# A change to a kernel

A Trainium2 kernel in raw Bass. Each change is traced through the code before it is run; then its result is given, and at the end why.

## The inputs

From the reference program:

~~~python
D_MODEL = 1024
BATCH = 1
SEQ = 512
DEPTH = 4
N_MIXERS = 3
EXPAND = 2
D_INNER = EXPAND * D_MODEL
POOL_WINDOWS = (2, 4, 8, 16)
N_POOL_GROUPS = len(POOL_WINDOWS)
POOL_GROUP = D_INNER // N_POOL_GROUPS
CONV_WIDTH = 3
N_HEADS = 16
QK_NOPE_DIM = 128
QK_ROPE_DIM = 64
V_HEAD_DIM = D_INNER // N_HEADS
Q_LORA_RANK = 384
KV_LORA_RANK = 256
MLA_IN_DIM = Q_LORA_RANK + KV_LORA_RANK + QK_ROPE_DIM + D_INNER
ATTN_SCALE = (QK_NOPE_DIM + QK_ROPE_DIM) ** -0.5
ROPE_BASE = 10000.0
Q_BLOCK = 128
NORM_EPS = 1e-6
MAX_POS_OFFSET = 1024
N_POOL = (DEPTH + 2) // 3
N_CONV = (DEPTH + 1) // 3
N_MLA = DEPTH // 3
DEPTH_2 = 1
HEAD_DIM = 64
SWA_HEADS = 4
SWA_KV_HEADS = 2
SWA_WINDOW = 128
SWA_BLOCK = 128
MOBA_HEADS = 4
MOBA_BLOCK = 256
MOBA_TOPK = 3
MOBA_QCHUNK = 64
DN_HEADS = 4
DN_HEAD_DIM = 128
DN_CONV = 4
DN_CHUNK = 64
D_FF = 2816
FFN_CONV = 3
NEG_INF = -1e30
SWA_Q = SWA_HEADS * HEAD_DIM
SWA_KV = SWA_KV_HEADS * HEAD_DIM
MOBA_W = MOBA_HEADS * HEAD_DIM
def setup_inputs(seed=0):
    out = dict(first_inputs(seed))
    for name, value in second_inputs(seed + 1).items():
        if name != "x":
            out[name + "_2"] = value
    return out
def setup_inputs(seed=0):
    import zlib
    import numpy as np
    out = dict(_drawn_inputs(seed))
    spreads = {}
    factors = {'mla_norm': 8.0,
     'mla_q_norm': 8.0,
     'mla_kv_norm': 8.0,
     'swa_sinks_2': 64.0,
     'ffn_conv_b_2': 3.436}
    for name, (base, spread) in spreads.items():
        noise = np.random.default_rng([zlib.crc32(name.encode()), seed]).standard_normal(out[name].shape)
        drawn = base * np.exp(spread * noise) if base else spread * noise
        out[name] = __import__('jax').numpy.asarray(drawn.astype(out[name].dtype))
    for name, factor in factors.items():
        out[name] = (out[name] * factor).astype(out[name].dtype)
    return out
~~~

## The kernel

This version passes the check below. Parts that the changes do not touch are left out, as marked.

~~~python
import concourse.bass as bass
import concourse.mybir as mybir
from contextlib import ExitStack
F32 = mybir.dt.float32
F32R = mybir.dt.float32r
I32 = mybir.dt.int32
ALU = mybir.AluOpType
ACT = mybir.ActivationFunctionType
AX = mybir.AxisListType
P = 128
S = 512
D = 1024
DI = 2048
DT = D // P
IT = DI // P
FF = 2816
FT = FF // P
# ... lines 18 to 38 left out
for _name, _n in (("pool_norm0", DT), ("pool_norm1", DT), ("conv_norm", DT), ("mla_norm", DT), ("final_norm", DT),
                  ("mix_pre", DT), ("mix_post", DT), ("ffn_pre", DT), ("ffn_post", DT),
                  ("pool_scale0", IT), ("pool_scale1", IT), ("conv_w", CONV * IT), ("q_norm", 3), ("kv_norm", 2),
                  ("ffn_conv_w", CONV * 2 * FT), ("ffn_conv_b", 2 * FT), ("dn_conv", 4 * 12), ("dn_norm", 1),
# ... lines 43 to 128 left out
        pe.append(("t", k))
        act.append(("pc", k))
    def valued(k):
        if k >= 0:
            pe.append(("pv", k))
            act.append(("mc", k))
    for c in range(1, CHUNKS):
        a, b = 2 * c, 2 * c + 1
        pe += [("s", a), ("nv", c), ("s", b)]
        act += [("ex", a)]
        turned(a - 2)
        pe += [("o", c)] + ([("su", c)] if c < CHUNKS - 1 else [])
        act += [("oc", c)] + ([("osq", c // 2)] if c % 2 else []) + [("ex", b)]
        valued(a - 3)
        turned(b - 2)
        valued(b - 3)
        dve += [("rs", a - 1), ("vn", c), ("mx", a), ("mx", b)] + ([("st", c)] if c < CHUNKS - 1 else []) + [("rs", a)]
    pe += [("ns", 0), ("ns", 1)]
    act += [("nl", 0), ("nl", 1)]
    turned(PAIRS - 2)
    pe += [("ns", 2)]
    act += [("nl", 2)]
    valued(PAIRS - 3)
    turned(PAIRS - 1)
    pe += [("ns", 3)]
    act += [("nl", 3)]
    valued(PAIRS - 2)
    act += each("nr")
    valued(PAIRS - 1)
    dve += [("rs", PAIRS - 1), "scaled"] + each("on")
    return pe, dve, act
class Rolled:
    def __init__(self, eng, times, pers):
        self.times, self.pers, self.loop = times, pers, eng.Fori(0, times)
    def __enter__(self):
        i = self.loop.__enter__()
        for c, per in self.pers.items():
            c.enter(i, per)
        return i
    def __exit__(self, *a):
        self.loop.__exit__(*a)
        if a[0] is None:
            for c in self.pers:
                c.leave(self.times)
def x_updates(phases):
    return sum(p in ("final", "mixer", "ffn") for p in phases)
def n_units(phases):
    per = {"pool0": 2 * IT + 2 * IT + IT + 4 * DT, "conv": 8 * IT + 4 * DT, "mla": 2 * 22 + UP_UNITS + 4 * DT,
           "final": 0, "mixer": 2 * 27 + 2 * DT, "ffn": 2 * 2 * FT + 6 * DT}
    per["pool1"] = per["pool0"]
    return sum(per[p] for p in phases) + RING
def program(nc, x_in, stream, params_in, consts_in, consts2_in, pos_in, out, phases):
    ctx = ExitStack()
    with ctx:
        def sb(name, shape, dt=F32, on=ctx):
            return on.enter_context(nc.sbuf_tensor(name, shape, dt))
        def sem(name):
            return ctx.enter_context(nc.semaphore(name))
        params = sb("params_sb", [P, NPARAMS])
        consts = sb("consts_sb", [P, NCONSTS])
        ones = sb("ones", [P, P])
        small = sb("small", [P, 16])
        gain_both = sb("gain_both", [P, DT])
        warm = sb("warm", [P, 1])
        x = sb("x_res", [P, DT, S])
        late = ExitStack()
        x_mat = sb("x_mat", [P, 4, 4, CHUNK], F32, late)
        y_mat = sb("y_mat", [P, 4, 4, CHUNK], F32, late)
        e_mat = sb("e_mat", [P, 4, 4, CHUNK], F32, late)
        eg = sb("eg", [P, 4, 4, P], F32, late)
        sb("behind_eg", [P, 4, 4, CHUNK], F32, late)
        v_tok = sb("v_tok", [P, 4, 3, P], F32, late)
        late.close()
        late = ExitStack()
        probs = sb("probs", [P, 3, 2, S], F32, late)
        osq = sb("osq", [P, 2, 4, P], F32, late)
        probs_t = sb("probs_t", [P, 2, 2, S], F32, late)
        late.close()
        late = ExitStack()
        v_heads = sb("v_heads", [P, 2, 4, S], F32, late)
# ... lines 209 to 216 stand in the diff
        stat_over = ExitStack()
        bias_b = sb("bias_b", [P, 4, S], F32, stat_over)
        stat_over.close()
        rstd = sb("rstd", [P, S])
        std = sb("std", [P, S])
        sq = sb("sq", [P, 2, S])
        ssum = sb("ssum", [P, S])
        cs = sb("cs", [P, S])
        ssum_gain = cs
# ... lines 226 to 233 stand in the diff
        z4 = sb("z4", [P, 4, S], F32, zone)
        zone.close()
        zone = ExitStack()
        cb = sb("cb", [P, S], F32, zone)
        hb = sb("hb", [P, S], F32, zone)
        qpad = sb("qpad", [P, 2 + S], F32, zone)
        yb = sb("yb", [P, S], F32, zone)
        zb = sb("zb", [P, S], F32, zone)
        zone.close()
        zone = ExitStack()
        gpad = sb("gpad", [P, 2, 2 + S], F32, zone)
        yg = sb("yg", [P, 2, S], F32, zone)
        y = sb("y", [P, DT, S], F32, zone)
        zone.close()
        spare.close()
        over = ExitStack()
        lat = sb("lat", [P, 5, S], F32, over)
        pos_i = sb("pos_i", [P, S], I32, over)
        turns_i = sb("turns_i", [P, S], I32, over)
        turns = sb("turns", [P, S], F32, over)
        angle = sb("angle", [P, 2, S], F32, over)
        tk = sb("tk", [P, S], F32, over)
        rlat = sb("rlat", [P, S], F32, over)
        sum_kv = sb("sum_kv", [P, S], F32, over)
        std_kv = sb("std_kv", [P, S], F32, over)
        sb("low_parts", [P, IT - 14, S], F32, over)
        lat_h = sb("lat_h", [P, 5, S], F32R, over)
        k_rot = sb("k_rot", [P, S], F32, over)
        zs = sb("zs", [P, IT, S], F32, over)
        lat_l = sb("lat_l", [P, 5, S], F32R, over)
        q_sin = sb("q_sin", [P, S], F32, over)
        qn = sb("qn", [P, 2, 2, S], F32, over)
        kn = sb("kn", [P, 2, 2, S], F32, over)
        qr = sb("qr", [P, 2, S], F32, over)
        sn = sb("sn", [P, S], F32, over)
        og = sb("og", [P, 2, S], F32, over)
        over.close()
        over = ExitStack()
        mixed = sb("mixed", [P, DT, S], F32, over)
        kb, decay = mixed[:, 0:4, :], mixed[:, 4:8, :]
        zc = sb("zc", [P, 4, S], F32, over)
        qf = sb("qf", [P, 4, S], F32, over)
        a_q = sb("a_q", [P, 2, S], F32, over)
        raw = sb("raw", [P, S], F32, over)
        rows = sb("rows", [P, S], F32, over)
        a_kv = sb("a_kv", [P, 2, S], F32, over)
        b_v = sb("b_v", [P, 2, S], F32, over)
        reset = sb("reset", [P, S], F32, over)
        cy = sb("cy", [P, 2, S], F32, over)
        kf = sb("kf", [P, 4, S], F32, over)
        vf = sb("vf", [P, 4, S], F32, over)
        b_q = sb("b_q", [P, 2, S], F32, over)
        b_k = sb("b_k", [P, 2, S], F32, over)
        xt = sb("xt", [P, 4, 4, CHUNK], F32, over)
        sb("behind_xt", [P, 4, 4, CHUNK], F32, over)
        squares_over = ExitStack()
        squares8 = sb("squares8", [P, 8, S], F32, squares_over)
        squares_over.close()
        vbeta = sb("vbeta", [P, 4, 4, P], F32, over)
        kdec = sb("kdec", [P, 4, 4, P], F32, over)
        state = sb("state", [P, 4, P], F32, over)
        vnew = sb("vnew", [P, S], F32, over)
        consts2 = sb("consts2_sb", [P, NCONSTS2], F32, over)
        cpad = sb("cpad", [P, 4 + S], F32, over)
        cols = sb("cols", [P, 4, 68], F32, over)
        ceg = sb("ceg", [P, 4, 4], F32, over)
        cbe = sb("cbe", [P, 4, 4], F32, over)
        ckd = sb("ckd", [P, 4, 4], F32, over)
        absy = std
        bias_a = cy.rearrange("p a (h k) -> p (a h) k", k=2 * P)
        egl = sb("egl", [P, 4, 8], F32, over)
        soft = sb("soft", [P, 2, 3, 2], F32, over)
        nega = sb("nega", [P, 1], F32, over)
        less_sinks = sb("less_sinks", [P, 4], F32, over)
        over.close()
        proj = ctx.enter_context(nc.psum_tensor("proj", [P, BANKS, S], F32))
        aux = ctx.enter_context(nc.psum_tensor("aux", [P, 4, S], F32))
        loaded = [sem("loaded0"), sem("loaded1")]
        norm_loaded = sem("norm_loaded")
        consts_loaded = sem("consts_loaded")
# ... lines 314 to 328 left out
        ah_done = sem("ah_done")
# ... lines 330 to 349 left out
        og_done = sem("og_done")
# ... lines 351 to 510 left out
        def _(pe):
# ... lines 512 to 536 left out
            def of_x(k):
                return xh[:, k, :], xl[:, k, :]
            def of_act(k):
                return act_h[:, k, :], act_l[:, k, :]
            def of_mixed(k):
                return act_h[:, OUT_ORDER[k], :], act_l[:, OUT_ORDER[k], :]
# ... lines 543 to 579 left out
            def latent_attention():
# ... lines 581 to 673 left out
                def out_blocks(first, n):
                    o, slot = proj[:, tile.n % BANKS, :], unit.n % RING
                    for b in range(first, first + n):
# ... lines 677 to 681 left out
                        pe.matmul(o, w_hi[:, slot, cols], act_h[:, b, :], start=(b == 0), stop=False)
                        pe.matmul(o, w_hi[:, slot, cols], act_l[:, b, :], start=False, stop=False)
                        mm = pe.matmul(o, w_lo[:, slot, cols], act_h[:, b, :], start=False, stop=(b == IT - 1))
# ... lines 685 to 1026 left out
            for n, ph in enumerate(phases):
                if ph.startswith("pool"):
                    project_in(IT)
                    with Rolled(pe, 4, {unit: 12, tile: 8}) as g:
                        for t in range(4):
                            products(tile.n % BANKS, 8, of_x)
                        for t in range(4):
                            products(tile.n % BANKS, 4, lambda c: (act_h[:, g * 4 + (4 + c), :], act_l[:, g * 4 + (4 + c), :]),
# ... lines 1035 to 1048 left out
                if ph == "ffn":
                    project_in(2 * FT)
                    project_out(FT, 6, al.n)
                    al.up(FT)
# ... lines 1053 to 1058 left out
        def _(act):
# ... lines 1060 to 1084 left out
            def operand_hi(f, gain, twice=False):
                act.activation(xh[:, f, :], x[:, f, :], ACT.Identity,
# ... lines 1087 to 1140 left out
            def operand(slot, wait, value):
                act.wait_ge(wait, value)
                act.activation(act_h[:, slot, :], prod[:, :], ACT.Copy).then_inc(ah_done, 1)
            def latent_attention():
# ... lines 1145 to 1194 left out
                def heads_hi(p):
                    for h in range(2):
                        act.wait_ge(og_done, 2 * p + h + 1)
                        act.activation(act_h[:, 2 * p + h, :], og[:, h, :], ACT.Copy).then_inc(ah_done, 1)
# ... lines 1199 to 1230 left out
            def hybrid_mixer():
# ... lines 1232 to 1365 left out
                def hi_of_mixed(k):
                    act.activation(act_h[:, k, :], mixed[:, k, :], ACT.Copy).then_inc(ah_done, 1)
# ... lines 1368 to 1424 left out
            for n, ph in enumerate(phases):
# ... lines 1426 to 1466 left out
                if ph == "ffn":
                    def gated(f, ahead_of_gate=2, ahead_of_product=2):
                        his(ahead_of_gate)
                        for t, at in enumerate((f, f + FT)):
# ... lines 1471 to 1480 left out
                    with Rolled(act, FT // 2 - 2, {unit: 8, tile: 4, gates: 2, silus: 2, prods: 2}) as i:
                        for t in range(2):
                            gated(i * 2 + (2 + t))
                    gated(FT - 2)
                    gated(FT - 1, 0, 0)
                    out_tiles_of_y(6)
        @block.vector
        def _(dve):
# ... lines 1489 to 1510 left out
            def operand_lo(f, gain, twice=False):
                dve.wait_ge(xh_done, hs.up())
                dve.scalar_tensor_tensor(xl[:, f, :], x[:, f, :], gain_both[:, bass.ds(f, 1)] if twice else par(gain, f),
                                         xh[:, f, :].bitcast(F32), ALU.mult, ALU.subtract).then_inc(xl_done, 1)
# ... lines 1515 to 1582 left out
            def rest(slot):
                als.up()
                dve.wait_ge(ah_done, als.now())
                dve.tensor_tensor(act_l[:, slot, :], prod[:, :], act_h[:, slot, :].bitcast(F32),
# ... lines 1587 to 1601 left out
            def latent_attention():
# ... lines 1603 to 1681 left out
                def heads_lo(p):
                    for h in range(2):
                        als.up()
                        dve.wait_ge(ah_done, als.now())
                        dve.tensor_tensor(act_l[:, 2 * p + h, :], og[:, h, :], act_h[:, 2 * p + h, :].bitcast(F32),
# ... lines 1687 to 1724 left out
            def hybrid_mixer():
# ... lines 1726 to 1864 left out
                def lo_of_mixed(k):
                    als.up()
                    dve.wait_ge(ah_done, als.now())
                    dve.tensor_tensor(act_l[:, k, :], mixed[:, k, :], act_h[:, k, :].bitcast(F32),
# ... lines 1869 to 1931 left out
            for n, ph in enumerate(phases):
# ... lines 1933 to 1986 left out
                if ph == "ffn":
                    link(dve.memset(gpad[:, :, 0:2], 0.0))
                    def other_taps(t, f):
                        dve.wait_ge(tap_done, taps.up())
                        link(dve.scalar_tensor_tensor(yg[:, t, :], gpad[:, t, 1:1 + S], par("ffn_conv_w", f + 2 * FT),
                                                      yg[:, t, :], ALU.mult, ALU.add))
                        return dve.scalar_tensor_tensor(yg[:, t, :], gpad[:, t, 2:2 + S],
                                                        par("ffn_conv_w", f + 4 * FT), yg[:, t, :], ALU.mult, ALU.add)
                    taps = Count()
                    with Rolled(dve, FT // 2, {unit: 8, tile: 4, gates: 2, silus: 2, prods: 2, als: 2, step: 6, taps: 4}) as i:
                        for t in range(2):
# ... lines 1998 to 2004 left out
                            link(other_taps(1, f + FT))
# ... lines 2006 to 2016 left out
def weight_blocks(a, phase):
# ... lines 2018 to 2098 left out
    if phase == "ffn":
        for f in range(FT):
# ... lines 2101 to 2173 left out
~~~

## The check

Each version is built for the chip and then run in the instruction-level simulator with its race detector on. The run must end, and the outputs must be finite and agree with the reference within bounds. A version can fail by a data race, a semaphore race, a deadlock, NaN or inf, wrong values, a read of memory that it has not written, or a refusal by the build. The simulator fills memory that was never written with NaN and refuses most reads of bytes that still belong to an earlier tile.

## Change 1, to the kernel above

~~~diff
--- before.py
+++ after.py
@@ -209,8 +209,10 @@
         pr = sb("pr", [P, 2, 2, S], F32, late)
         pt = sb("pt", [P, 2, 2, S], F32, late)
         late.close()
-        xh = sb("xh", [P, DT, S], F32R)
-        xl = sb("xl", [P, DT, S], F32R)
+        xh = sb("xh", [P, DT, S + 1], F32R)[:, :, 0:S]
+        sb("behind_xh", [P, 8])
+        xl = sb("xl", [P, DT, S + 1], F32R)[:, :, 0:S]
+        sb("behind_xl", [P, 8])
         w_stage = sb("w_stage", [P, RING, S])
         w_hi = sb("w_hi", [P, RING, S], F32R)
         w_lo = sb("w_lo", [P, RING, S], F32R)
@@ -226,8 +228,8 @@
         prod = sb("prod", [P, S])
         r_final = prod
         spare = ExitStack()
-        act_l = sb("act_l", [P, FT, S], F32R, spare)
-        act_h = sb("act_h", [P, FT, S], F32R, spare)
+        act_l = sb("act_l", [P, FT * S + 4], F32R, spare)[:, 4:].rearrange("p (a b) -> p a b", b=S)
+        act_h = sb("act_h", [P, FT * S + 4], F32R, spare)[:, 4:].rearrange("p (a b) -> p a b", b=S)
         zone = ExitStack()
         upad = sb("upad", [P, 2, PAD + S], F32, zone)
         wsum = sb("wsum", [P, S], F32, zone)
~~~

### Trace

1. The hunks, in diff order.
 - `xh` and `xl`: rows grow from 512 to 513 F32R elements and are viewed through `[:, :, 0:S]`. Each is followed by an 8-element filler, `behind_xh` or `behind_xl`.
 - `act_l` and `act_h`, inside `spare`: each is allocated flat at FT*S + 4 = 22*512 + 4 = 11268 elements, viewed from element 4 on, and rearranged to [P, 22, 512].
 - No semaphore, PSUM bank or instruction changes.

2. Is the new `xh` view legal? Row k starts at element 513*k, so row 1 starts 2052 bytes in and row 7 at 14364 bytes. The Trainium skill's SBUF page asks only for a start at a multiple of the element size, 4 bytes here, and all of these are. Each printed use takes one row: `xh[:, k, :]` in `of_x`, `xh[:, f, :]` in `operand_hi`, and `xh[:, f, :].bitcast(F32)` in `operand_lo`. One row is 512 contiguous elements and never touches the pad element, so the pad is not read there. Growth is 32 + 32 bytes per buffer, 128 in all, and the total cannot be formed from the printed lines. This hunk closes.

3. Are the `act_l` and `act_h` views well formed? 11268 - 4 = 11264 = 22*512, so the rearrange divides evenly. The start is 16 bytes in, which is aligned. Partitions still come from dim 0. The shape seen by users is unchanged.

4. Where do the rows now lie against other tensors? `spare.close()` frees the region, and both `over` stacks restart at its base. Let the base be element 0.
 - Before: `act_l[k]` is at 512k and `act_h[k]` at 512*(22+k).
 - After: `act_l[k]` is at 512k + 4. `act_h` is allocated at 11272, so `act_h[k]` is at 512*(22+k) + 12.
 - The `zone` tensors follow `act_h` and simply move by 16 elements, clear of both. The pool, conv and ffn zones therefore stay disjoint from the operands.

5. The first `over` stack, in units of 512: lat 0–4, pos_i 5, turns_i 6, turns 7, angle 8–9, tk 10, rlat 11, sum_kv 12, std_kv 13, low_parts 14–15, lat_h 16–20, k_rot 21, zs 22–37, lat_l 38–42. These tensors did not move. Formerly `act_h[k]` lay exactly on `zs[k]`; now it covers `zs[k]` columns 12–511 and `zs[k+1]` columns 0–11.

6. Does that hurt latent attention? `heads_hi(p)` waits `og_done, 2 * p + h + 1` and writes `act_h[:, 2 * p + h, :]`.
 - Trip p=0, h=0: wait for 1, then write `act_h[0]`, damaging `zs[1]` columns 0–7 and on to 11. At h=1 the wait is for 2, and `zs[2]` is damaged.
 - Middle, p=3, h=1: `act_h[7]` damages `zs[8]`.
 - Last, p=7, h=1: `act_h[15]` enters `lat_l[0]` columns 0–11.
 The reader of `zs` is left out. If row k+1 is still to be read for the next head, it is overwritten early. A one-head wait protects the old exact overlay, not a neighbour. `act_l[15]` likewise enters `lat_h` columns 0–3. This is a strong suspicion, but the deciding reads are not printed.

7. The second `over` stack: `mixed` is at 0–7, so `act_l[k]` lay exactly on `mixed[k]`. The printed lo step is `dve.tensor_tensor(act_l[:, k, :], mixed[:, k, :], act_h[:, k, :].bitcast(F32)`, which was an exact in-place subtraction. Now `act_l[k]` covers `mixed[k]` columns 4–511 and `mixed[k+1]` columns 0–3.
 - k=0: the write lands in `mixed[1]` columns 0–3.
 - k=3: in `mixed[4]`.
 - k=7: in `zc` columns 0–3.
 If k+1 is processed after k, its operand is already damaged in four tokens.

8. Does anything order that spill against the other reader? ScalarE runs `act.activation(act_h[:, k, :], mixed[:, k, :], ACT.Copy).then_inc(ah_done, 1)`. VectorE waits only for `ah_done` at its own count, `als.now()`. At lo(0) that covers hi(0), not hi(1). So the write of `mixed[1]` columns 0–3 and the hi(1) read of them are on two engines, and no printed wait lies between them. The architecture page of the Trainium skill says engines synchronise only through semaphores. The call order is left out, but a one-behind pairing leaves exactly this pair unordered.

9. `act_h[0..7]` in that stack spans 22–29 plus 12 elements, over b_v, reset, cy and kf. The spill stays inside kf, already overlaid by row 7, so this place adds no fault.

10. Ranking: the displaced overlays break two in-place handovers. ScalarE's `act_h` write against the neighbouring `zs` row and VectorE's `act_l` write against the neighbouring `mixed` row are unordered cross-engine accesses, which the race detector would meet during the run. If unseen waits ordered every such write before the read of the neighbouring row, the simulator would likely refuse that read, since its first columns would then belong to `act_h` or `act_l`. The forecast is a data race, with wrong values second.

Verdict before the run: it fails with a data race (chance of passing: 4 in 100).

### Result

The version failed with a data race.

~~~text
RaceCondition: Single-core race (core 0)
WRITE(act_h) without proper synchronization with prior op READ(zs) which is DVE instruction #485, but this WRITE is only synchronized with DVE instructions through #484.
Prior Instruction I-11825 : DVE TensorTensor out=[dt.float32@og_set+512:[[1024, 128], [1, 512]]] in=[dt.float32@proj_set+512:[[2048, 128], [1, 512]], dt.float32@zs_set+512:[[8192, 128], [1, 512]]] op=AluOpType.mult  update:S[og_done]++1
Current Instruction I-8416 : ACT Activation wait:S[og_done]>=1 out=[dt.float32r@act_h_set+4:[[11268, 128], [1, 512]]] in=[dt.float32@og_set:[[1024, 128], [1, 512]], 0, 1, 0] func=ActivationFunctionType.Copy  update:S[ah_done]++1
~~~

## Trying a fix

Step 6 found it: ScalarE's `act_h_set+4`, row 0, waits `og_done` >= 1, through DVE #484, while DVE #485 reads `zs_set+512`, row 1. A repair can realign `zs`, as well as step 7's `mixed` and step 9's overlays, with the moved operands.

~~~diff
--- before.py
+++ after.py
@@ -250,4 +250,5 @@
         spare.close()
         over = ExitStack()
+        sb("before_lat", [P, 4], F32, over)
         lat = sb("lat", [P, 5, S], F32, over)
         pos_i = sb("pos_i", [P, S], I32, over)
@@ -262,5 +263,5 @@
         lat_h = sb("lat_h", [P, 5, S], F32R, over)
         k_rot = sb("k_rot", [P, S], F32, over)
-        zs = sb("zs", [P, IT, S], F32, over)
+        zs = sb("zs", [P, IT * S + 4], F32, over)[:, 4:].rearrange("p (a b) -> p a b", b=S)
         lat_l = sb("lat_l", [P, 5, S], F32R, over)
         q_sin = sb("q_sin", [P, S], F32, over)
@@ -272,5 +273,5 @@
         over.close()
         over = ExitStack()
-        mixed = sb("mixed", [P, DT, S], F32, over)
+        mixed = sb("mixed", [P, DT * S + 4], F32, over)[:, 4:].rearrange("p (a b) -> p a b", b=S)
         kb, decay = mixed[:, 0:4, :], mixed[:, 4:8, :]
         zc = sb("zc", [P, 4, S], F32, over)
@@ -280,8 +281,7 @@
         rows = sb("rows", [P, S], F32, over)
         a_kv = sb("a_kv", [P, 2, S], F32, over)
-        b_v = sb("b_v", [P, 2, S], F32, over)
-        reset = sb("reset", [P, S], F32, over)
-        cy = sb("cy", [P, 2, S], F32, over)
-        kf = sb("kf", [P, 4, S], F32, over)
+        under_h = sb("under_h", [P, 9 * S + 4], F32, over)[:, 4:].rearrange("p (a b) -> p a b", b=S)
+        b_v, reset = under_h[:, 0:2, :], under_h[:, 2, :]
+        cy, kf = under_h[:, 3:5, :], under_h[:, 5:9, :]
         vf = sb("vf", [P, 4, S], F32, over)
         b_q = sb("b_q", [P, 2, S], F32, over)
~~~

`zs` now starts at 22*512 + 12, as `act_h` does, and `mixed` at 4, as `act_l` does; `under_h` starts with `act_h` again, and `lat_h` begins 4 elements past where `act_l[15]` ends. The one-head waits therefore protect exact overlays. Each `over` stack grows by at least 8 elements, an unknown against the space total, and left-out uses of the new views or of the padded `xh` could still object. The balance favours a pass. Chance of passing: 83 in 100.

The patched version passed the check.

The run confirms that the patched version, which was not run on a chip, passes with the padded rows and the lead-ins kept. The patch cures the fault by restoring the overlay and adds no wait. It gives up 16 elements per `over` stack and the separate allocations of `b_v`, `reset`, `cy` and `kf`. No run tested the `mixed` or `under_h` hunk alone, so their need is unproven. Without `before_lat`, `zs` would start before `act_h`, and `act_h[0]` would still enter the first columns of `zs[1]`.

## Why change 1 failed

A semaphore wait protects only the bytes whose last reader comes no later than the increment waited for. Before the change `act_h[k]` lay exactly on `zs[k]`, so the wait for head k's product also covered the last read of every byte overwritten. The Trainium skill's architecture page says that engines synchronise only through semaphores and calls unsynced access a real hazard, so a chip could read damaged `zs[1]` values. Whether it would in a given run: not run.

The trace in hindsight. The forecast was right, and step 6 decided it: "wait for 1, then write `act_h[0]`, damaging `zs[1]` columns 0–7". It called the reader of `zs` left out, and the message supplies it.

Step 9 is false at "already overlaid by row 7". Row 7 lay on unit 29, `kf[2]`, while the spill is unit 30, `kf[3]` columns 0–11. Whether `kf[3]` is still needed then is not printed, so "adds no fault" did not follow.

Steps 7 and 8, on `act_l` over `mixed`, and step 10 where it calls that pair unordered, rest on an unprinted call order. No run tested them alone, and the patched version realigns that overlay together with the others.

Step 2 said "This hunk closes" too early. The `late` tensors start at the same base as `xh`, and it did not recompute them against the moved `xh` and `xl` rows. The padded `xh` and `xl` stay in the patched version, so its conclusion is settled for the check.

To carry over. When a buffer that is overlaid in place on other tensors moves against them, for instance by a lead-in or a longer allocation, recompute each row against the overlaid rows, and check whether the waits still cover the last use of every byte the row now touches.
